# A change to a kernel

A Trainium2 kernel in raw Bass. Each change is traced through the code before it is run; then its result is given, and at the end why.

## The inputs

From the reference program:

~~~python
D_MODEL = 2048
BATCH = 1
SEQ = 256
DEPTH = 2
N_MIXERS = 2
N_POOL_LAYERS = (DEPTH + 1) // 2
N_DSA_LAYERS = DEPTH // 2
POOL_WINDOWS = (2, 4, 8, 16)
N_POOL_GROUPS = 4
POOL_GROUP = D_MODEL // N_POOL_GROUPS
HEAD_DIM = 128
N_HEADS = D_MODEL // HEAD_DIM
N_KV_HEADS = 4
KV_GROUP = N_HEADS // N_KV_HEADS
IDX_HEADS = 16
IDX_DIM = 128
INDEX_TOPK = 256
Q_BLOCK = 128
ROPE_THETA = 500000.0
ROT_DIM = HEAD_DIM // 4
Q_COLS = N_HEADS * HEAD_DIM
K_COLS = N_KV_HEADS * HEAD_DIM
V_COLS = N_KV_HEADS * HEAD_DIM
IQ_COLS = IDX_HEADS * IDX_DIM
IK_COLS = IDX_DIM
IW_COLS = IDX_HEADS
DSA_IN = Q_COLS + K_COLS + V_COLS + IQ_COLS + IK_COLS + IW_COLS
N_MEM = 256
XATTN_HEADS = 4
XATTN_DIM = 128
XATTN_WIDTH = XATTN_HEADS * XATTN_DIM
D_FF = ((8 * D_MODEL + 3 * 256 - 1) // (3 * 256)) * 256
NORM_EPS = 1e-6
kernel_name = "hybrid_pool_dsa_memxattn_block"
_drawn_inputs = setup_inputs
def setup_inputs(seed: int = 0) -> dict:
    key = jax.random.key(seed)
    ks = jax.random.split(key, 16)
    f32 = jnp.float32
    D = D_MODEL
    x = jax.random.normal(ks[0], (BATCH, SEQ, D), f32)
    mem = jax.random.normal(ks[1], (BATCH, N_MEM, D), f32)
    offset = jax.random.randint(ks[2], (BATCH, 1), 0, 4096, dtype=jnp.int32)
    positions = (offset + jnp.arange(SEQ, dtype=jnp.int32)[None, :]).astype(jnp.int32)
    norm_gains = 1.0 + 0.02 * jax.random.normal(ks[3], (DEPTH, 6, D), f32)
    mem_norm = 1.0 + 0.02 * jax.random.normal(ks[4], (D,), f32)
    pool_w = jax.random.normal(ks[5], (N_POOL_LAYERS, N_POOL_GROUPS, POOL_GROUP, POOL_GROUP), f32) * POOL_GROUP ** -0.5
    pool_scale = 1.0 + 0.02 * jax.random.normal(ks[6], (N_POOL_LAYERS, D), f32)
    dsa_w_in = jax.random.normal(ks[7], (N_DSA_LAYERS, D, DSA_IN), f32) * D ** -0.5
    dsa_w_out = jax.random.normal(ks[8], (N_DSA_LAYERS, Q_COLS, D), f32) * Q_COLS ** -0.5
    xattn_wq = jax.random.normal(ks[9], (DEPTH, D, XATTN_WIDTH), f32) * D ** -0.5
    xattn_wkv = jax.random.normal(ks[10], (DEPTH, D, 2 * XATTN_WIDTH), f32) * D ** -0.5
    xattn_wo = jax.random.normal(ks[11], (DEPTH, XATTN_WIDTH, D), f32) * XATTN_WIDTH ** -0.5
    ffn_w_gate_up = jax.random.normal(ks[12], (DEPTH, D, 2 * D_FF), f32) * D ** -0.5
    ffn_w_down = jax.random.normal(ks[13], (DEPTH, D_FF, D), f32) * D_FF ** -0.5
    return {"x": x, "mem": mem, "positions": positions, "norm_gains": norm_gains,
            "mem_norm": mem_norm, "pool_w": pool_w, "pool_scale": pool_scale,
            "dsa_w_in": dsa_w_in, "dsa_w_out": dsa_w_out, "xattn_wq": xattn_wq,
            "xattn_wkv": xattn_wkv, "xattn_wo": xattn_wo,
            "ffn_w_gate_up": ffn_w_gate_up, "ffn_w_down": ffn_w_down}
def setup_inputs(seed=0):
    import zlib
    import numpy as np
    out = dict(_drawn_inputs(seed))
    spreads = {}
    factors = {}
    for name, (base, spread) in spreads.items():
        noise = np.random.default_rng([zlib.crc32(name.encode()), seed]).standard_normal(out[name].shape)
        drawn = base * np.exp(spread * noise) if base else spread * noise
        out[name] = __import__('jax').numpy.asarray(drawn.astype(out[name].dtype))
    for name, factor in factors.items():
        out[name] = (out[name] * factor).astype(out[name].dtype)
    return out
~~~

## The kernel

This version passes the check below. Parts that the changes do not touch are left out, as marked.

~~~python
import numpy as np
import concourse.bass as bass
from concourse import mybir
from contextlib import ExitStack
F32 = mybir.dt.float32
F32R = mybir.dt.float32r
I32 = mybir.dt.int32
ALU = mybir.AluOpType
ACT = mybir.ActivationFunctionType
AX_X = mybir.AxisListType.X
P = 128
T = 256
HALVES = T // P
D = 2048
C = D // P
D_FF = 5632
CF = D_FF // P
LAYERS = 2
POOL_WINDOWS = (2, 4, 8, 16)
REACH = P + max(POOL_WINDOWS)
HEADS, KV_HEADS, IDX_HEADS, X_HEADS = 16, 4, 16, 4
# ... lines 22 to 24 left out
SCALE = float(P) ** -0.5
# ... lines 26 to 31 left out
AHEAD = 4
LAG = 1
MEM_PARTS = C // 2
BANKS = 4
FULL = C // 2
PAIR = 2
DOWN = CF // 2
GLU_GROUPS = D_FF // (2 * P)
OUT_GROUPS = C // BANKS
IDX_UNITS = C // 4
UNITS = (4 * FULL + OUT_GROUPS * PAIR + LAYERS * (FULL + OUT_GROUPS * PAIR + GLU_GROUPS * FULL + OUT_GROUPS * DOWN)
         + IDX_UNITS + 10 * FULL + OUT_GROUPS * FULL)
N_GAINS = 6 * LAYERS + 2
MEM_GAIN, POOL_SCALE = 6 * LAYERS, 6 * LAYERS + 1
# ... lines 46 to 54 left out
class Plan:
    def __init__(self):
        self.place, self.start, self.end, self.units, self.norm = {}, {}, {}, 0, {}
        self.in_set, self.last, self.pending, self.sum_before = [0, 0], 1, {}, {}
# ... lines 59 to 61 left out
        self.group(("mem_keys", 0), FULL)
        self.sum_squares("mem")
        self.turn(("means", 0))
        self.group(("mem_values", 0), FULL)
        self.turn(("means", 1))
        for g in range(OUT_GROUPS):
            self.group(("pool", g), PAIR)
        self.group(("mem_values", 1), FULL)
        self.sum_squares("mixed0")
        self.group(("cross_q", 0), FULL)
        self.sum_squares("before_cross0")
        self.group(("mem_keys", 1), FULL)
        self.cross(0)
        self.ffn(0)
        self.group("idx", IDX_UNITS)
        self.sum_squares("before_mix1")
        for name in SPARSE:
            self.group(name, FULL)
            for _, turn in BESIDE.get(name, ()):
                self.turn(turn, beside=True)
        for g in range(1, OUT_GROUPS):
            self.group(("att_out", g), FULL)
        self.sum_squares("mixed1")
        self.group(("cross_q", 1), FULL)
# ... lines 86 to 88 left out
        assert self.units == UNITS
    def _put(self, name, beside=False):
        which = 1 - self.last
        self.place[name] = which, self.in_set[which]
# ... lines 93 to 96 left out
        if self.last in self.pending:
            self.sum_before[name] = self.pending.pop(self.last)
    def group(self, name, units):
# ... lines 100 to 102 left out
        self.end[name] = self.units
# ... lines 104 to 107 left out
    def sum_squares(self, name):
        self.norm[name] = 1 - self.last, len(self.norm)
        self.set_before[name] = self.in_set[1 - self.last]
        self.pending[1 - self.last] = name
    def cross(self, l):
        self._put(("cross", l), beside=l == 0)
        for g in range(OUT_GROUPS):
            self.group(("cross_out", l, g), PAIR)
        self.sum_squares(f"crossed{l}")
    def ffn(self, l):
        self.group(("glu", l, 0), FULL)
        self.sum_squares(f"before_ffn{l}")
        for g in range(1, GLU_GROUPS):
            self.group(("glu", l, g), FULL)
        for g in range(OUT_GROUPS):
            self.group(("down", l, g), DOWN)
        self.sum_squares(f"ffn{l}")
SPARSE = tuple(("iq", g) for g in range(4)) + ("keys", "values") + tuple(("q", g) for g in range(4)) + (("att_out", 0),)
BESIDE = {
    ("iq", 0): ((4, ("weights", 0)),),
    ("iq", 1): ((5, ("logits", 0)),), ("iq", 2): ((5, ("logits", 1)),), ("iq", 3): ((5, ("logits", 2)),),
    "keys": ((5, ("logits", 3)),), ("q", 1): ((5, ("scores", 0)),),
# ... lines 130 to 133 left out
SUMS = ("mem", "before_cross0", "before_ffn0", "before_mix1", "before_cross1", "before_ffn1")
ROW_SUMS = ("mem", "before_ffn0", "before_mix1", "before_ffn1", "mixed0", "crossed0", "ffn0", "mixed1", "crossed1", "ffn1")
TOKEN_SUMS = ("mem", "before_cross0", "before_mix1", "before_cross1")
Y_ADDED = OUT_GROUPS - 1
Y_SQUARED = OUT_GROUPS - 1 + BANKS
# ... lines 139 to 141 left out
MIXED = ("mixed0", "crossed0", "ffn0", "mixed1", "crossed1", "ffn1")
# ... lines 143 to 148 left out
def hybrid_trunk(nc, xT, x_tokens, memT, positions, averages, vectors, constants, weights, outT, kv_store):
    plan = Plan()
    place_of, start, end, norm = plan.place, plan.start, plan.end, plan.norm
    ctx = ExitStack()
    with ctx:
        at = [(nc.sbuf_base + 31) // 32 * 32]
        def place(name, shape, dt, offset=None):
            size = int(np.prod(shape[1:])) * 4
            if offset is None:
                offset = at[0]
                at[0] += (size + 31) // 32 * 32
            return nc.alloc_sbuf_tensor_at(name, shape, dt, offset=offset)
        def sem(name):
            return ctx.enter_context(nc.semaphore(name))
        K = 1024
        h = place("h", [P, C, T], F32)
        x_at = at[0]
        X = place("X", [P, C, 2 * T], F32R)
# ... lines 167 to 177 left out
        vec = place("vec", [P, N_GAINS, C], F32)
# ... lines 179 to 181 left out
        rstd_pre = place("rstd_pre", [P, T + HALVES], F32)
        rstd_mem = place("rstd_mem", [P, T + HALVES], F32)
        hsum = place("hsum", [P, T], F32)
        cos = place("cos", [ROT, T], F32)
# ... lines 186 to 192 stand in the diff
        total = place("total", [P, 8], F32)
        rtotal = place("rtotal", [P, 8], F32)
        top8 = place("top8", [P, HALVES, 8], F32)
# ... lines 196 to 199 left out
        y_mix = place("y_mix", [P, C, T], F32, base + 64 * K)
        y_ffn = place("y_ffn", [P, C, T], F32, x_at + 16 * K)
        kv = place("kv", [P, 2, BANKS, T], F32, base + 80 * K)
        XM = place("XM", [P, C, 2 * T], F32R, base)
        kv1 = place("kv1", [P, 2, BANKS, T], F32, base + 32 * K)
        average = place("average", [P, len(POOL_WINDOWS), REACH + P], F32, base + 40 * K)
        mem = place("mem", [P, C, T], F32, base + 48 * K)
# ... lines 207 to 216 left out
        keys = place("keys", [P, KV_HEADS, T], F32, base + 8 * K)
# ... lines 218 to 228 left out
        ps = ctx.enter_context(nc.psum_tensor("ps", [P, 2 * BANKS, 2 * T], F32))
# ... lines 230 to 238 left out
        def over(row, n):
            return row.unsqueeze(1).to_broadcast([row.shape[0], n, T])
# ... lines 241 to 253 left out
        std_ready = sem("std_ready")
# ... lines 255 to 265 left out
        npeak_ready = sem("npeak_ready")
# ... lines 267 to 273 left out
        rstd_ready = sem("rstd_ready")
# ... lines 275 to 295 left out
        def filled(eng, name):
            if name in end:
                eng.wait_ge(units_used, end[name])
            else:
                eng.wait_ge(psum_filled, plan.filled[name])
# ... lines 301 to 306 left out
        def _(sp):
# ... lines 308 to 318 left out
            with sp.Fori(1, UNITS // RING - 1) as i:
# ... lines 320 to 322 left out
            for n in range(4):
                sp.wait_ge(h_ready, C * (len(MIXED) - 1) + 4 * n + 4)
# ... lines 325 to 327 left out
        def _(pool):
            def add_square(n, c):
                pool.wait_ge(h_squared, C * n + c + 1)
                if c == 0:
                    nc.gpsimd.tensor_copy(hsum[:, :], sq[:, 0, :]).then_inc(h_added, 1)
                else:
                    pool.wait_ge(h_added, C * n + c)
                    nc.gpsimd.tensor_tensor(hsum[:, :], hsum[:, :], sq[:, c % BANKS, :], ALU.add).then_inc(h_added, 1)
            for c in range(C):
                add_square(0, c)
            for m, name in enumerate(MIXED):
                pool.wait_ge(rstd_ready, norm[name][1] + 1)
                y = y_ffn if name.startswith("ffn") else y_mix
                for c in range(DVE_SCALES, C + DVE_SCALES + POOL_LEAD):
                    if c < C:
                        nc.gpsimd.tensor_tensor(y[:, c, :], y[:, c, :], rstd_post[:, :], ALU.mult).then_inc(y_scaled, 1)
                    done = c - DVE_SCALES - POOL_LEAD
                    if m + 1 < len(SUMS) and done >= 0:
                        if done == 0:
                            pool.wait_ge(ss_ready, norm[SUMS[m]][1] + 1)
                        add_square(m + 1, done)
        @block.scalar
        def _(act):
            seen = Seen(act)
            split = [0]
# ... lines 353 to 360 left out
            def split_until(n):
                while split[0] < min(n, UNITS):
                    split_hi(split[0] // RING * RING, split[0] % RING)
                    split[0] += 1
# ... lines 365 to 371 left out
            def low_out(name, n=BANKS):
                filled(act, name)
                low_free()
                last_low[0] = name
                nc.scalar.activation(low[:, 0:n, :], banks(name)[:, 0:n, T:2 * T], ACT.Copy).then_inc(low_ready, 1)
            def root(name):
                which, n = norm[name]
                act.wait_ge(ss_ready, n + 1)
                if n:
                    act.wait_ge(rstd_ready, n)
                cols = slice(0 if name in ROW_SUMS else T, T + HALVES if name in TOKEN_SUMS else T)
# ... lines 383 to 389 stand in the diff
                    if g > 2:
                        act.wait_ge(y_added, m * Y_ADDED + g - 2)
                    nc.scalar.activation((sq if g > 1 else squares)[:, :, :], y[:, BANKS * (g - 1):BANKS * g, :], ACT.Square).then_inc(y_squared, 1)
                if g < OUT_GROUPS - 1:
                    if gain is None:
                        low_out(group)
                    else:
                        filled(act, group)
                        low_free()
                        last_low[0] = group
                        for b in range(BANKS):
                            ins = nc.scalar.activation(low[:, b, :], banks(group)[:, b, T:2 * T], ACT.Copy, scale=scale(b))
# ... lines 402 to 404 left out
                    elif not name.startswith("crossed"):
# ... lines 406 to 408 left out
                last_low[0] = group
                for b in range(BANKS):
                    if b < BANKS - 1:
                        seen.next(bank_filled)
                    else:
                        filled(act, group)
                    nc.scalar.activation(low[:, b, :], banks(group)[:, b, T:2 * T], ACT.Copy, scale=scale(b)).then_inc(low_ready, 1)
                    if b == 0:
                        square_group()
                    if b == 1:
                        act.wait_ge(y_added, m * Y_ADDED + OUT_GROUPS - 2)
                    for done in ([], [0], [1, 2], [3])[b]:
                        if done < BANKS - 1:
                            act.wait_ge(y_ready, m * (BANKS - 1) + done + 1)
                        else:
                            read_out(act, group)
                        nc.scalar.activation(sq[:, done, :], y[:, BANKS * g + done, :], ACT.Square).then_inc(y_squared, 1)
            def square_h(src, name, c):
# ... lines 427 to 440 stand in the diff
            act.wait_ge(consts_in, 32)
            load_table(ACT.Sqrt)
            for c in range(C):
                if c % 2 == 0:
                    act.wait_ge(mem_in[c // 2], 16)
                nc.scalar.activation(XM[:, c, 0:T], mem[:, c, :], ACT.Copy,
                                     scale=vec[:, MEM_GAIN, c:c + 1]).then_inc(x_hi_ready, 1)
                square_h(mem[:, c, :], "mem", c)
                if c % 2:
                    split_until(c // 2 + 1 if c // 2 < AHEAD else split[0] + 1)
            act.dma_start(h[:, :, :], xT).then_inc(x_in, 16)
            act.wait_ge(x_squared, HALVES)
            nc.scalar.activation(x_rstd[:, 1, :], x_rstd[:, 0, :], ACT.Sqrt, scale=1.0 / D, bias=const("eps")).then_inc(x_std_ready, 1)
            def means_out(n):
                filled(act, ("means", n))
                for c in range(8 * n, 8 * n + 8):
                    nc.scalar.activation(X[:, c, 0:T], means_at(c), ACT.Copy, scale=vec[:, 0, c:c + 1]).then_inc(x_hi_ready, 1)
            split_until(end["mem_keys", 0] + 2)
            low_out(("mem_keys", 0))
            root("mem")
            split_until(end["mem_keys", 0] + AHEAD)
            means_out(0)
            def memory_values(l):
                filled(act, ("mem_values", l))
                act.wait_ge(rstd_ready, 1)
                for th in range(HALVES):
                    ins = nc.scalar.activation((kv, kv1)[l][:, 1, 2 * th:2 * th + 2, :],
                                               banks(("mem_values", l))[:, th, :].rearrange("p (a t) -> p a t", a=2),
                                               ACT.Copy, scale=rstd_mem[:, T + th:T + th + 1])
                ins.then_inc(read_signal(("mem_values", l)), 1)
            split_until(end["mem_values", 0] + AHEAD)
# ... lines 472 to 475 left out
                nc.scalar.activation(table[:, :], red[:, n, :], ACT.Sin).then_inc(rope_ready, 1)
            for g in range(OUT_GROUPS):
# ... lines 478 to 490 stand in the diff
                    nc.scalar.activation(xpT[:, hd, :, :], banks(name)[:, hd, :].rearrange("p (m t) -> p m t", m=2),
                                         ACT.Copy).then_inc(head_T, 1)
# ... lines 493 to 495 left out
                for hd in range(X_HEADS):
                    seen.next(npeak_ready)
# ... lines 498 to 504 stand in the diff
                    split_until(end["mem_keys", 1])
                for hd in range(X_HEADS):
                    head_T_out(hd)
                if l == 0:
                    split_until(end["mem_keys", 1] + 2)
# ... lines 510 to 512 left out
                if l == 0:
                    split_until(end["mem_keys", 1] + AHEAD)
                    low_out(("mem_keys", 1))
                for g in range(OUT_GROUPS):
                    output_group(y_mix, f"crossed{l}", ("cross_out", l, g), g)
                root(f"crossed{l}")
                split_until(end["cross_out", l, OUT_GROUPS - 1] + AHEAD)
                residual(6 * l + 4, f"before_ffn{l}")
            def ffn(l):
                def glu(i, g):
                    which, n = place_of["glu", l, g]
                    before, m = place_of["glu", l, g - 1] if g else place_of["cross_out", l, OUT_GROUPS - 1]
                    act.wait_ge(units_used, i * (2 * FULL) + end["glu", l, g])
# ... lines 526 to 531 left out
                for g in range(2):
                    split_until(end["glu", l, g] + AHEAD)
# ... lines 534 to 537 left out
                with act.Fori(0, GLU_GROUPS // 2 - 1) as i:
                    for k in range(2):
                        for j in range(FULL):
                            split_hi(i * (2 * FULL) + split[0], FULL * k + j)
                        glu(i, 2 + k)
                split[0] += (GLU_GROUPS - 2) * FULL
                last_low[0] = "glu", l, GLU_GROUPS - 1
                for g in range(OUT_GROUPS):
                    if g == OUT_GROUPS - 1:
                        seen.count["bank_filled"] = seen.count.get("bank_filled", 0) + BANKS - 1
                    output_group(y_ffn, f"ffn{l}", ("down", l, g), g)
                root(f"ffn{l}")
                split_until(end["down", l, OUT_GROUPS - 1] + AHEAD)
            cross_attention(0)
            act.wait_ge(mem_keys_out, 2)
            read_out(act, ("mem_values", 1))
# ... lines 554 to 560 stand in the diff
            filled(act, "idx")
            low_free()
            last_low[0] = "idx"
            nc.scalar.activation(low[:, 0, :], banks("idx")[:, 0, T:2 * T], ACT.Copy)
            nc.scalar.activation(low[0:IDX_HEADS, 1, :], banks("idx")[0:IDX_HEADS, 1, T:2 * T], ACT.Copy).then_inc(low_ready, 1)
            def sparse_turn(name):
# ... lines 567 to 569 left out
                if what == "logits":
# ... lines 571 to 573 left out
                    nc.scalar.activation(masked[:, :, :], banks(name)[:, :, 0:KEYS], ACT.Relu, scale=SCALE).then_inc(read_signal(name), 1)
                elif what == "scores":
                    seen.next(npeak_ready)
                    for i in range(HALVES * BANKS):
# ... lines 578 to 586 stand in the diff
                else:
                    filled(act, name)
                    nc.scalar.activation(attended[:, BANKS * g:BANKS * g + BANKS, 0:T], banks(name)[:, :, 0:T], ACT.Copy).then_inc(att_hi_ready, 1)
            for name in SPARSE:
                for unit, turn in BESIDE.get(name, ()):
                    split_until(start[name] + unit + AHEAD)
                    sparse_turn(turn)
                if name == "values":
                    load_table(ACT.Exp)
                    split_until(end["values"] + AHEAD)
                    filled(act, "values")
                    act.wait_ge(rstd_ready, norm["before_mix1"][1] + 1)
                    for th in range(HALVES):
                        ins = nc.scalar.activation(values[:, th, :], banks("values")[:, th, :], ACT.Copy,
                                                   scale=rstd_pre[:, T + th:T + th + 1])
                    ins.then_inc(read_signal("values"), 1)
                elif name != ("att_out", 0):
                    split_until(end[name] + AHEAD)
                    low_out(name)
            for g in range(OUT_GROUPS):
                output_group(y_mix, "mixed1", ("att_out", g), g)
            root("mixed1")
            split_until(end["att_out", OUT_GROUPS - 1] + AHEAD)
            residual(6 + 2, "before_cross1")
# ... lines 611 to 613 left out
        def _(dve):
            seen = Seen(dve)
            split = [0]
            v = nc.vector
            def step(ins):
                ins.then_inc(dve_step, 1)
                seen.next(dve_step)
# ... lines 621 to 624 left out
            def split_until(n):
                while split[0] < min(n, UNITS):
                    split_lo(split[0] // RING * RING, split[0] % RING)
                    split[0] += 1
# ... lines 629 to 632 left out
            def one_over_root(name, out):
                n = norm[name][1]
                cols = slice(0 if name in ROW_SUMS else T, T + HALVES if name in TOKEN_SUMS else T)
                dve.wait_ge(std_ready, n + 1)
                v.reciprocal(out[:, cols], std[:, cols]).then_inc(rstd_ready, 1)
                dve.wait_ge(rstd_ready, n + 1)
            def x_low(src, gain, c, out, wait=1, signal=x_ready):
                if wait:
                    seen.next(x_hi_ready, wait)
# ... lines 642 to 648 stand in the diff
                    c = BANKS * g + b
                    if gain is None:
                        return v.tensor_tensor(y[:, c, :], out[:, b, 0:T], low[:, b, :], ALU.add)
                    return v.scalar_tensor_tensor(y[:, c, :], out[:, b, 0:T], vec[:, gain, c:c + 1], low[:, b, :], ALU.mult, ALU.add)
# ... lines 653 to 657 left out
                if not per_bank:
                    if gain is None:
                        add_low(y[:, BANKS * g:BANKS * g + BANKS, :], group)
                    else:
# ... lines 662 to 664 left out
                        ins.then_inc(read_signal(group), 1)
                        read_out(dve, group)
# ... lines 667 to 669 left out
                for b in range(BANKS):
                    seen.next(low_ready)
                    add_bank(b).then_inc(y_ready if b < BANKS - 1 else read_signal(group), 1)
                    if b == 0:
                        add_squares()
                    if b == BANKS - 2:
                        step(v.tensor_tensor(squares[:, 0:2, :], squares[:, 0:2, :], squares[:, 2:4, :], ALU.add))
                        v.tensor_tensor(squares[:, 0, :], squares[:, 0, :], squares[:, 1, :], ALU.add).then_inc(y_added, 1)
                        seen.next(y_added)
# ... lines 679 to 685 stand in the diff
                    if c < DVE_SCALES:
                        step(v.tensor_tensor(y[:, c, :], y[:, c, :], rstd_post[:, :], ALU.mult))
                    else:
                        seen.next(y_scaled)
                    v.scalar_tensor_tensor(h[:, c, :], y[:, c, :], vec[:, gain, c:c + 1], h[:, c, :],
                                           ALU.mult, ALU.add).then_inc(h_ready, 1)
                    if next_gain is None:
                        continue
                    if c:
                        dve.wait_ge(h_ready, done + c)
                        x_low(h[:, c - 1, :], next_gain, c - 1, X)
# ... lines 697 to 704 stand in the diff
                step(v.tensor_tensor(dst, dst, over(sin[:, :], n), ALU.mult))
                step(v.tensor_tensor(src, src, over(cos[:, :], n), ALU.mult))
                v.tensor_tensor(src, src, dst, ALU.add).then_inc(q_ready, 1)
                seen.next(q_ready)
            dve.wait_ge(consts_in, 32)
            for c in range(C):
# ... lines 711 to 713 left out
                if c % 2:
                    split_until(c // 2 + 1 if c // 2 < AHEAD else split[0] + 1)
                if c in (C - 5, C - 1):
                    th = c // (C - 1)
                    dve.wait_ge(x_tok_in[th], 16)
                    v.tensor_tensor_reduce(x_square[:, th, :], x_tok[:, th, :], x_tok[:, th, :], 1.0, 0.0,
                                           ALU.mult, ALU.add, x_rstd[:, 0, th:th + 1]).then_inc(x_squared, 1)
            dve.wait_ge(x_std_ready, 1)
            step(v.reciprocal(x_rstd[:, 2, :], x_rstd[:, 1, :]))
            for th in range(HALVES):
                v.tensor_scalar(x_tok[:, th, :], x_tok[:, th, :], x_rstd[:, 2, th:th + 1], None, ALU.mult).then_inc(x_normed, 1)
            def rotary_angles():
                dve.wait_ge(pos_in, 16)
                step(v.tensor_copy(pos_f[:, :], pos_i[:, :]))
                step(v.tensor_scalar(ang[:, :], pos_f[:, :], const("inv")[0:ROT, :], None, ALU.mult))
                for n, quarter in enumerate((0.25, 0.0)):
                    r = red[:, n, :]
                    step(v.tensor_scalar(turns_[:, :], ang[:, :], float(1 / (2 * np.pi)), quarter, ALU.mult, ALU.add))
                    step(v.tensor_scalar(turns_[:, :], turns_[:, :], ROUND, None, ALU.add))
                    step(v.tensor_scalar(turns_[:, :], turns_[:, :], -ROUND, None, ALU.add))
                    step(v.scalar_tensor_tensor(r, turns_[:, :], -TWO_PI_A, ang[:, :], ALU.mult, ALU.add))
                    step(v.scalar_tensor_tensor(r, turns_[:, :], -TWO_PI_B, r, ALU.mult, ALU.add))
                    step(v.scalar_tensor_tensor(r, turns_[:, :], -TWO_PI_C, r, ALU.mult, ALU.add))
                    if quarter:
                        step(v.tensor_scalar(r, r, float(np.pi / 2), PI_BELOW, ALU.add, ALU.min))
                    else:
                        step(v.tensor_scalar(r, r, PI_BELOW, None, ALU.min))
                    step(v.tensor_scalar(r, r, -PI_BELOW, None, ALU.max))
                v.tensor_scalar(red[:, 1, :], red[:, 1, :], const("sign")[0:ROT, :], None, ALU.mult).then_inc(ang_ready, 1)
            def memory_keys(l):
                keys_out = (kv, kv1)[l][:, 0, :, :]
                add_low(keys_out, ("mem_keys", l))
                if l == 0:
                    one_over_root("mem", rstd_mem)
                v.tensor_tensor(keys_out, keys_out, over(rstd_mem[:, 0:T], BANKS), ALU.mult).then_inc(mem_keys_out, 1)
# ... lines 749 to 751 left out
            split_until(end["mem_keys", 0] + 2)
            memory_keys(0)
            split_until(end["mem_keys", 0] + AHEAD)
            means_out(0)
            split_until(start["mem_values", 0] + 7)
            rotary_angles()
            split_until(end["mem_values", 0] + AHEAD)
            means_out(1)
            dve.wait_ge(x_in, 16)
# ... lines 761 to 767 stand in the diff
                    ins = v.tensor_scalar(p(i), p(i), rtotal[:, i:i + 1], None, ALU.mult)
# ... lines 769 to 781 stand in the diff
                def head_peak(hd):
# ... lines 783 to 789 stand in the diff
                for hd in range(X_HEADS):
                    head_peak(hd)
                    if hd:
                        head_probs(hd - 1)
                head_probs(X_HEADS - 1)
                if l == 0:
                    split_until(end["mem_keys", 1] + 2)
# ... lines 797 to 799 left out
                                    ALU.subtract).then_inc(att_ready if hd < X_HEADS - 1 else read_signal(name), 1)
                if l == 0:
                    split_until(end["mem_keys", 1] + AHEAD)
# ... lines 803 to 809 stand in the diff
                    which, n = place_of["glu", l, g]
                    out = bank_set(which)
                    dve.wait_ge(low_ready, i * 2 + (low_before + g + 1))
# ... lines 813 to 816 left out
                    v.tensor_tensor(gu[:, :, :], gu[:, :, :], over(rstd_pre[:, 0:T], BANKS), ALU.mult).then_inc(gu_scaled, 1)
                    dve.wait_ge(gu_scaled, i * 2 + (l * GLU_GROUPS + g + 1))
                    dve.wait_ge(silu_ready, i * 2 + (l * GLU_GROUPS + g + 1))
                    v.tensor_tensor(hid[:, :, :], act_gate[:, :, :], gu[:, 2:4, :], ALU.mult).then_inc(hid_ready, 1)
# ... lines 821 to 824 left out
                for g in range(2):
                    split_until(end["glu", l, g] + AHEAD)
                    if g == 0:
                        one_over_root(f"before_ffn{l}", rstd_pre)
                    glu(0, g)
                with dve.Fori(0, GLU_GROUPS // 2 - 1) as i:
                    for k in range(2):
                        for j in range(FULL):
                            split_lo(i * (2 * FULL) + split[0], FULL * k + j)
                        glu(i, 2 + k)
                split[0] += (GLU_GROUPS - 2) * FULL
                seen.count["low_ready"] += GLU_GROUPS
                dve.wait_ge(hidden_ready, (l + 1) * GLU_GROUPS)
                for g in range(OUT_GROUPS):
# ... lines 839 to 845 stand in the diff
            step(v.tensor_tensor(ik[:, :], banks("idx")[:, 0, 0:T], low[:, 0, :], ALU.add))
            v.tensor_tensor(iw_rows[:, :], banks("idx")[0:IDX_HEADS, 1, 0:T], low[0:IDX_HEADS, 1, :],
                            ALU.add).then_inc(read_signal("idx"), 1)
            read_out(dve, "idx")
            step(v.tensor_tensor(ik[:, :], ik[:, :], rstd_pre[:, 0:T], ALU.mult))
            rotate(ik[:, :].unsqueeze(1), 1)
# ... lines 852 to 858 stand in the diff
                    step(v.max(top8[:, th, :], work[:, cols]))
                    step(v.match_replace(work[:, cols], top8[:, th, :], work[:, cols], TAKEN))
            def sparse_turn(name):
                what, g = name
                if what == "weights":
                    filled(dve, name)
                    for th in range(HALVES):
                        ins = v.tensor_scalar(iw[:, th, :], banks(name)[:, th, 0:IDX_HEADS], rstd_pre[:, T + th:T + th + 1], IW_SCALE,
# ... lines 867 to 872 stand in the diff
                        for th, cols in enumerate((slice(0, P), slice(P, KEYS))):
                            hd = BANKS * g + b
                            ins = v.scalar_tensor_tensor(score[:, cols], masked[:, b, cols], iw[:, th, hd:hd + 1], score[:, cols],
                                                         ALU.mult, ALU.add)
# ... lines 877 to 879 left out
                            else:
                                step(ins)
                elif what == "scores":
                    filled(dve, name)
                    for i in range(HALVES * BANKS):
                        b, th = divmod(i, HALVES)
                        cols = slice(0, P) if th == 0 else slice(P, KEYS)
                        ins = v.tensor_tensor_reduce(masked[:, b, cols], banks(name)[:, b, cols], mask[:, cols], 1.0, TAKEN,
# ... lines 888 to 898 stand in the diff
                    v.tensor_tensor(out[:, :, T:2 * T], banks(name)[:, :, 0:T], out[:, :, 0:T].bitcast(F32),
                                    ALU.subtract).then_inc(read_signal(name), 1)
            step(v.memset(score[:, :], 0.0))
            for name in SPARSE:
                for unit, turn in BESIDE.get(name, ()):
                    split_until(start[name] + unit + AHEAD)
                    sparse_turn(turn)
                if name == "values":
                    step(v.tensor_tensor(work[:, :], score[:, :], causal, ALU.add))
                    for _ in range(TOPK // 8):
                        split_until(split[0] + 1)
                        take_8()
                    step(v.tensor_scalar(mask[:, :], work[:, :], TAKEN_BELOW, NEG, ALU.is_gt, ALU.mult))
                    step(v.tensor_tensor(mask[:, :], mask[:, :], causal, ALU.add))
                elif name == "keys":
                    heads_out(keys, name)
                elif name[0] in ("iq", "q"):
                    heads_out(quad[name[1] % 2], name)
            for g in range(OUT_GROUPS):
                output_group(y_mix, "mixed1", ("att_out", g), g)
            residual(y_mix, "mixed1", 6 + 1, 6 + 2)
            cross_attention(1)
            ffn(1)
            residual(y_ffn, "ffn1", 6 + 5)
        @block.tensor
        def _(pe):
# ... lines 925 to 930 left out
            def sum_squares(name):
                which, n = norm[name]
                out = bank_set(which)[:, BANKS - 1, :]
                if plan.set_before[name]:
                    pe.wait_ge(set_read[which], plan.set_before[name])
                if name in MIXED:
                    m = MIXED.index(name)
                    for b in range(BANKS):
# ... lines 939 to 941 left out
                        pe.wait_ge(y_squared, m * Y_SQUARED + OUT_GROUPS + b)
                        ins = mm(out[:, 0:T], ones, sq[:, b, :], start=b == 0, stop=b == BANKS - 1)
                else:
                    pe.wait_ge(h_added, (SUMS.index(name) + 1) * C)
# ... lines 946 to 951 left out
            def group(name, units, x, x_wait=None, i=0, unit_step=0, between={}, bank_by_bank=False):
                set_free(name, i)
                out, u0 = banks(name), start[name]
                def product(j, kk, b):
                    k, slot = 2 * j + kk, (u0 + j) % RING
                    if k == 0 and b == BANKS - 1 and name in plan.sum_before:
                        pe.wait_ge(std_ready, norm[plan.sum_before[name]][1] + 1)
# ... lines 959 to 985 left out
            def named(name, x, x_wait=None, **more):
                group(name, end[name] - start[name], x, x_wait, **more)
# ... lines 988 to 995 left out
            def token_group(name, x, between={}):
                set_free(name)
                for j in range(FULL):
# ... lines 999 to 1002 left out
                    for kk in range(2):
                        k = 2 * j + kk
                        w = slice(kk * BANKS * P, (kk + 1) * BANKS * P)
                        ins = tokens_product(lambda th: banks(name)[:, th, :], x(k), w_hi[:, u % RING, w], w_lo[:, u % RING, w],
                                             k == 0, k == C - 1)
# ... lines 1008 to 1016 left out
            def means(n):
# ... lines 1018 to 1022 left out
                for c in range(8 * n, 8 * n + 8):
                    if c == 8 * n + 6 and name in plan.sum_before:
                        pe.wait_ge(std_ready, norm[plan.sum_before[name]][1] + 1)
# ... lines 1026 to 1041 left out
            for g in range(OUT_GROUPS):
                named(("pool", g), lambda k: X[:, BANKS * g + k, :], lambda k: mean_there(BANKS * g + k),
                      bank_by_bank=g == OUT_GROUPS - 1)
            token_group(("mem_values", 1), in_XM, {2: lambda: sum_squares("mixed0")})
            def cross_attention(l):
                name = "cross", l
                out = banks(name)
                def scores():
                    set_free(name)
                    read_out(pe, ("cross_q", l))
                    if l:
                        pe.wait_ge(kv_loaded, 16)
                    else:
                        pe.wait_ge(mem_keys_out, 1)
                    for hd in range(X_HEADS):
                        for th in range(HALVES):
                            ins = mm(out[:, hd, th * T:th * T + T], xq[:, hd, th * P:th * P + P], kv[:, 0, hd, :], start=True, stop=True)
                        ins.then_inc(head_filled, 1)
                def transposed(hd):
                    pe.wait_ge(probs_ready, probs_before[l] + hd + 1)
                    for m in range(2):
# ... lines 1063 to 1072 left out
                named(("cross_q", l), in_X, next_x)
                sum_squares(f"before_cross{l}")
# ... lines 1075 to 1087 left out
                for g in range(OUT_GROUPS):
                    named(("cross_out", l, g), in_X, attention_there if g == 0 else None, bank_by_bank=g == OUT_GROUPS - 1)
                sum_squares(f"crossed{l}")
            def ffn(l):
# ... lines 1092 to 1094 left out
                with pe.Fori(0, GLU_GROUPS // 2 - 1) as i:
                    for k in range(2):
                        group(("glu", l, 2 + k), FULL, in_X, i=i, unit_step=2 * FULL)
# ... lines 1098 to 1100 left out
                with pe.Fori(0, OUT_GROUPS // 2) as i:
                    for k in range(2):
                        group(("down", l, k), DOWN, lambda c: hidden[:, c, :], hidden_there if k == 0 else None,
# ... lines 1104 to 1107 left out
            set_free("idx")
            out = banks("idx")
            for j in range(IDX_UNITS):
                u = start["idx"] + j
                pe.wait_ge(lo_ready, u + 1)
                for kk in range(4):
# ... lines 1114 to 1117 left out
                    mm(out[:, 0, T:2 * T], w_lo[:, u % RING, w], X[:, k, 0:T], start=False, stop=k == C - 1)
                    w = slice(kk * 2 * P + P, kk * 2 * P + P + IDX_HEADS)
                    mm(out[0:IDX_HEADS, 1, :], w_hi[:, u % RING, w], X[:, k, :], start=k == 0, stop=False)
                    ins = mm(out[0:IDX_HEADS, 1, T:2 * T], w_lo[:, u % RING, w], X[:, k, 0:T], start=False, stop=k == C - 1)
                ins.then_inc(units_used, 1)
            sum_squares("before_mix1")
# ... lines 1124 to 1130 left out
            def sparse_turn(name):
# ... lines 1132 to 1140 left out
                elif what == "scores":
                    query_key(name, quad[g % 2], keys[:, g, :])
# ... lines 1143 to 1173 left out
            for g in range(1, OUT_GROUPS):
                named(("att_out", g), in_attended, bank_by_bank=g == OUT_GROUPS - 1)
# ... lines 1176 to 1181 left out
def kernel(**inputs):
# ... lines 1183 to 1187 left out
    q, k, v, iq, ik, iw = (w_in[:, x:y] for x, y in zip(edges, edges[1:]))
    W = BANKS * P
    stream = np.empty((UNITS, P, UNIT), np.float32)
    plan = Plan()
    for name, n in plan.weights:
        at = plan.start[name]
        kind, l, g = (tuple(name) if isinstance(name, tuple) else (name,)) + (None,) * (3 - (len(name) if isinstance(name, tuple) else 1))
        cols = lambda w, g: w[:, g * W:(g + 1) * W]
        if kind == "idx":
            both = np.concatenate([ik, iw, np.zeros((D, 2 * P - P - IDX_HEADS), np.float32)], 1)
# ... lines 1198 to 1205 left out
        elif kind == "cross_q":
            w = a["xattn_wq"][l]
        elif kind == "cross_out":
# ... lines 1209 to 1219 left out
        elif kind == "keys":
# ... lines 1221 to 1226 left out
    def by_feature(x):
        return np.ascontiguousarray(x.T.reshape(C, P, x.shape[0]).transpose(1, 0, 2))
    gains = np.concatenate([a["norm_gains"].reshape(6 * LAYERS, D), a["mem_norm"][None], a["pool_scale"]])
    vectors = np.ascontiguousarray(gains.reshape(N_GAINS, C, P).transpose(2, 0, 1))
# ... lines 1231 to 1254 left out
    out = nc.dram_tensor("outT", (P, C, T), F32, kind="ExternalOutput").ap()
# ... lines 1256 to 1260 left out
~~~

## The check

Each version is built for the chip and then run in the instruction-level simulator with its race detector on. The run must end, and the outputs must be finite and agree with the reference within bounds. A version can fail by a data race, a semaphore race, a deadlock, NaN or inf, wrong values, a read of memory that it has not written, or a refusal by the build. The simulator fills memory that was never written with NaN and refuses most reads of bytes that still belong to an earlier tile.

## Change 1, to the kernel above

~~~diff
--- before.py
+++ after.py
@@ -186,7 +186,7 @@
         sin = place("sin", [ROT, T], F32)
         iw = place("iw", [P, HALVES, IDX_HEADS], F32)
         x_rstd = place("x_rstd", [P, 3, HALVES], F32)
-        cross_scale = place("cross_scale", [P, 2, HALVES], F32)
+        query_scale = place("query_scale", [P, 2, HALVES], F32)
         warm = place("warm", [P, 32], F32)
         peak = place("peak", [P, 8], F32)
         npeak = place("npeak", [P, 8], F32)
@@ -383,7 +383,8 @@
                 nc.scalar.activation(std[:, cols], bank_set(which)[:, BANKS - 1, cols], ACT.Sqrt,
                                      scale=1.0 / D, bias=const("eps")).then_inc(std_ready, 1)
             def output_group(y, name, group, g, gain=None):
-                split_until(end[group] + (AHEAD if g < OUT_GROUPS - 1 else 2))
+                short = end[group] - start[group] == PAIR
+                split_until(end[group] + (AHEAD if g < OUT_GROUPS - 1 - short else 2))
                 scale = lambda b: 1.0 if gain is None else vec[:, gain, BANKS * g + b:BANKS * g + b + 1]
                 m = MIXED.index(name)
                 def square_group():
@@ -427,14 +428,14 @@
                 if c >= BANKS:
                     act.wait_ge(h_added, C * SUMS.index(name) + c - BANKS + 1)
                 nc.scalar.activation(sq[:, c % BANKS, :], src, ACT.Square).then_inc(h_squared, 1)
-            def residual(gain, name, lag=LAG + 1, until=UNITS):
+            def residual(gain, name, split_after=range(LAG + 1, C // 2)):
                 for c in range(C):
                     seen.next(h_ready)
                     nc.scalar.activation(X[:, c, 0:T], h[:, c, :], ACT.Copy,
                                          scale=vec[:, gain, c:c + 1]).then_inc(x_hi_ready, 1)
                     square_h(h[:, c, :], name, c)
-                    if c % 2 and c // 2 >= lag:
-                        split_until(min(split[0] + 1, until))
+                    if c % 2 and c // 2 in split_after:
+                        split_until(split[0] + 1)
             act.dma_start(vec[:, :, :], vectors).then_inc(consts_in, 16)
             act.dma_start(consts[:, :], constants).then_inc(consts_in, 16)
             act.dma_start(pos_i[:, :], positions.to_broadcast([ROT, T])).then_inc(pos_in, 16)
@@ -478,13 +479,14 @@
                 output_group(y_mix, "mixed0", ("pool", g), g, POOL_SCALE)
             split_until(start["mem_values", 1] + 6)
             root("mixed0")
-            residual(2, "before_cross0", 0)
+            residual(2, "before_cross0", range(C // 2))
             memory_values(1)
             def cross_attention(l):
-                split_until(end["cross_q", l] + AHEAD)
+                split_until(end["cross_q", l] + 2)
+                low_out(("cross_q", l))
                 root(f"before_cross{l}")
                 load_table(ACT.Exp)
-                low_out(("cross_q", l))
+                split_until(end["cross_q", l] + AHEAD)
                 name = ("cross", l)
                 def head_T_out(hd):
                     act.wait_ge(head_filled, l * len(CROSS) + CROSS.index(("T", hd)) + 1)
@@ -498,7 +500,7 @@
                     for th in range(HALVES):
                         i = HALVES * hd + th
                         ins = nc.scalar.activation(xp[:, hd, th, :], banks(name)[:, hd, th * T:(th + 1) * T], ACT.Exp,
-                                                   scale=cross_scale[:, 0, th:th + 1], bias=npeak[:, i:i + 1],
+                                                   scale=query_scale[:, 0, th:th + 1], bias=npeak[:, i:i + 1],
                                                    accum_out=total[:, i:i + 1])
                     ins.then_inc(exp_ready, 1)
                 if l == 0:
@@ -554,7 +556,7 @@
             act.dma_start(kv_store, kv1[:, :, :, :]).then_inc(kv_stored, 16)
             act.wait_ge(kv_stored, 16)
             ffn(0)
-            residual(6, "before_mix1", until=end["idx"])
+            residual(6, "before_mix1", (3, 5))
             act.dma_start(kv[:, :, :, :], kv_store).then_inc(kv_loaded, 16)
             split_until(end["idx"] + AHEAD)
             root("before_mix1")
@@ -578,9 +580,12 @@
                         b, th = divmod(i, HALVES)
                         cols = slice(0, P) if th == 0 else slice(P, KEYS)
                         ins = nc.scalar.activation(probs[:, b, cols], masked[:, b, cols], ACT.Exp,
-                                                   scale=SCALE, bias=npeak[:, i:i + 1], accum_out=total[:, i:i + 1])
+                                                   scale=query_scale[:, 0, th:th + 1], bias=npeak[:, i:i + 1],
+                                                   accum_out=total[:, i:i + 1])
                         if i % BANKS == BANKS - 1:
                             ins.then_inc(exp_ready, 1)
+                            if g < 3:
+                                split_until(split[0] + 1)
                 elif what == "T":
                     filled(act, name)
                     nc.scalar.activation(probsT[:, :, :], banks(name)[:, :, 0:KEYS], ACT.Copy).then_inc(read_signal(name), 1)
@@ -642,7 +647,8 @@
                 v.scalar_tensor_tensor(out[:, c, T:2 * T], src, vec[:, gain, c:c + 1],
                                        out[:, c, 0:T].bitcast(F32), ALU.mult, ALU.subtract).then_inc(signal, 1)
             def output_group(y, name, group, g, gain=None):
-                split_until(end[group] + (AHEAD if g < OUT_GROUPS - 1 else 2))
+                short = end[group] - start[group] == PAIR
+                split_until(end[group] + (AHEAD if g < OUT_GROUPS - 1 - short else 0 if short and g == OUT_GROUPS - 1 else 2))
                 per_bank = g == OUT_GROUPS - 1
                 out = banks(group)
                 def add_bank(b):
@@ -679,7 +685,7 @@
                 seen.next(y_ready, BANKS - 1)
                 read_out(dve, group)
                 seen.next(y_squared, BANKS)
-            def residual(y, name, gain, next_gain=None, lag=LAG, until=UNITS):
+            def residual(y, name, gain, next_gain=None, split_after=range(LAG, C // 2)):
                 one_over_root(name, rstd_post)
                 done = MIXED.index(name) * C
                 for c in range(C):
@@ -697,8 +703,8 @@
                     if c == C - 1:
                         dve.wait_ge(h_ready, done + C)
                         x_low(h[:, c, :], next_gain, c, X)
-                    if c % 2 and c // 2 >= lag:
-                        split_until(min(split[0] + 1, until))
+                    if c % 2 and c // 2 in split_after:
+                        split_until(split[0] + 1)
             def rotate(q, n):
                 src, dst = q[0:ROT], swap[:, 0:n, :]
                 step(v.stream_shuffle(dst, src, [(r + ROT // 2) % ROT for r in range(ROT)]))
@@ -761,7 +767,10 @@
             for g in range(OUT_GROUPS):
                 output_group(y_mix, "mixed0", ("pool", g), g, POOL_SCALE)
             split_until(start["mem_values", 1] + 6)
-            residual(y_mix, "mixed0", 1, 2, 1)
+            residual(y_mix, "mixed0", 1, 2, range(1, C // 2))
+            def query_scales():
+                step(v.tensor_scalar(query_scale[:, 0, :], rstd_pre[:, T:T + HALVES], SCALE, None, ALU.mult))
+                step(v.tensor_scalar(query_scale[:, 1, :], rstd_pre[:, T:T + HALVES], -SCALE, None, ALU.mult))
             def normalise(p, i, n, signal):
                 step(v.reciprocal(rtotal[:, i:i + n], total[:, i:i + n]))
                 for i in range(i, i + n):
@@ -769,13 +778,13 @@
                 ins.then_inc(signal, 1)
                 seen.next(signal)
             def cross_attention(l):
-                split_until(end["cross_q", l] + AHEAD)
-                one_over_root(f"before_cross{l}", rstd_pre)
-                step(v.tensor_scalar(cross_scale[:, 0, :], rstd_pre[:, T:T + HALVES], SCALE, None, ALU.mult))
-                step(v.tensor_scalar(cross_scale[:, 1, :], rstd_pre[:, T:T + HALVES], -SCALE, None, ALU.mult))
+                split_until(end["cross_q", l] + 2)
                 seen.next(low_ready)
                 name = "cross_q", l
                 v.tensor_tensor(xq[:, :, :], banks(name)[:, :, 0:T], low[:, :, :], ALU.add).then_inc(read_signal(name), 1)
+                one_over_root(f"before_cross{l}", rstd_pre)
+                query_scales()
+                split_until(end["cross_q", l] + AHEAD)
                 name = "cross", l
                 def order(what, hd):
                     return l * len(CROSS) + CROSS.index((what, hd)) + 1
@@ -783,7 +792,7 @@
                     i = HALVES * hd
                     dve.wait_ge(head_filled, order("s", hd))
                     step(v.reduce_max(peak[:, i:i + HALVES], banks(name)[:, hd, :].rearrange("p (t m) -> p t m", t=HALVES), AX_X))
-                    v.tensor_tensor(npeak[:, i:i + HALVES], peak[:, i:i + HALVES], cross_scale[:, 1, :], ALU.mult).then_inc(npeak_ready, 1)
+                    v.tensor_tensor(npeak[:, i:i + HALVES], peak[:, i:i + HALVES], query_scale[:, 1, :], ALU.mult).then_inc(npeak_ready, 1)
                 def head_probs(hd):
                     seen.next(exp_ready)
                     normalise(lambda i: xp[:, i // HALVES, i % HALVES, :], HALVES * hd, HALVES, probs_ready)
@@ -803,7 +812,8 @@
                     memory_keys(1)
                 for g in range(OUT_GROUPS):
                     output_group(y_mix, f"crossed{l}", ("cross_out", l, g), g)
-                residual(y_mix, f"crossed{l}", 6 * l + 3, 6 * l + 4)
+                split_until(end["cross_out", l, OUT_GROUPS - 1] + 1)
+                residual(y_mix, f"crossed{l}", 6 * l + 3, 6 * l + 4, range(C // 2))
             def ffn(l):
                 low_before = seen.count["low_ready"]
                 def glu(i, g):
@@ -839,7 +849,7 @@
                     output_group(y_ffn, f"ffn{l}", ("down", l, g), g)
             cross_attention(0)
             ffn(0)
-            residual(y_ffn, "ffn0", 5, 6, until=end["idx"])
+            residual(y_ffn, "ffn0", 5, 6, (1, 2, 4, 6))
             split_until(end["idx"] + AHEAD)
             one_over_root("before_mix1", rstd_pre)
             seen.next(low_ready)
@@ -852,7 +862,9 @@
             def heads_out(q, name):
                 split_until(end[name] + AHEAD)
                 add_low(q[:, :, :], name)
-                step(v.tensor_tensor(q[:, :, :], q[:, :, :], over(rstd_pre[:, 0:T], BANKS), ALU.mult))
+                if name == "keys":
+                    step(v.tensor_tensor(q[:, :, :], q[:, :, :], over(rstd_pre[:, 0:T], BANKS), ALU.mult))
+                split_until(split[0] + 1)
                 rotate(q, BANKS)
             def take_8():
                 for th, cols in enumerate((slice(0, P), slice(P, KEYS))):
@@ -867,6 +879,9 @@
                                               ALU.mult, ALU.mult)
                     ins.then_inc(read_signal(name), 1)
                     read_out(dve, name)
+                    for th in range(HALVES):
+                        step(v.tensor_scalar(iw[:, th, :], iw[:, th, :], rstd_pre[:, T + th:T + th + 1], None, ALU.mult))
+                    query_scales()
                 elif what == "logits":
                     read_out(dve, name)
                     for b in range(BANKS):
@@ -888,11 +903,15 @@
                                                      ALU.add, ALU.max, peak[:, i:i + 1])
                     ins.then_inc(read_signal(name), 1)
                     read_out(dve, name)
-                    v.tensor_scalar(npeak[:, :], peak[:, :], -SCALE, None, ALU.mult).then_inc(npeak_ready, 1)
+                    v.tensor_tensor(npeak[:, :].rearrange("p (b t) -> p b t", b=BANKS), peak[:, :].rearrange("p (b t) -> p b t", b=BANKS),
+                                    query_scale[:, 1, :].unsqueeze(1).to_broadcast([P, BANKS, HALVES]),
+                                    ALU.mult).then_inc(npeak_ready, 1)
                     for half in range(2):
                         seen.next(exp_ready)
                         normalise(lambda i: probs[:, i // HALVES, slice(0, P) if i % HALVES == 0 else slice(P, KEYS)],
                                   half * BANKS, BANKS, probs_ready)
+                        if g < 3:
+                            split_until(split[0] + 1)
                 elif what == "o":
                     seen.next(att_hi_ready)
                     out = attended[:, BANKS * g:BANKS * g + BANKS]
~~~

### Trace

1. The diff in order.
- `cross_scale` becomes `query_scale`, same `[P, 2, HALVES]`.
- ACT `output_group` gives short groups 2 units ahead from g = 2.
- ACT `residual` takes `split_after` and drops the cap `until`.
- ACT `cross_attention` runs `low_out` before `root`.
- The Exp scale is renamed. ffn0's residual splits after (3, 5).
- Sparse Exp uses `query_scale`, with added splits for g < 3.
- DVE `output_group`, `residual` and `cross_attention` are altered likewise, and `query_scales` is new.
- `crossed` gets a split before its residual. ffn0 splits after (1, 2, 4, 6).
- `heads_out` multiplies by `rstd_pre` only for keys and adds a split.
- `weights` multiplies `iw` again. `npeak` becomes a broadcast product, and `scores` gains splits.

2. Who writes `query_scale` before each Exp? In cross attention, `one_over_root` waits for `rstd_ready`, then `query_scales()` runs two `step`s, each waited on. `head_peak` later increments `npeak_ready`, and ACT does `seen.next(npeak_ready)` before Exp. In the sparse layer the writer is the `weights` turn, beside `("iq", 0)`, ahead of scores 0. `TOKEN_SUMS` contains `before_mix1`, so columns T and T+1 of `rstd_pre` exist. That read is fed.

3. Can a rewrite overtake an ACT read? The sparse rewrite follows cross attention 0, where DVE took `exp_ready` for all four heads. The rewrite in cross attention 1 follows the sparse scores, where DVE took `exp_ready` twice per group. Both rewrites are ordered.

4. Do the removed multiplications change the values? Query groups now hold q without its token factor. Rotation is linear. A query token is the partition of the score banks, so `query_scale[:, 0, th:th + 1]` supplies rstd·SCALE per row, and `npeak` = -peak·rstd·SCALE matches it. Since rstd is positive, the maximum is preserved. For the indexer, ReLU commutes with a positive factor: `iw` gets rstd·IW_SCALE, then rstd again for iq. Keys retain their multiplication, and `ik` still has its own. The constants `NEG` and `TAKEN` are in lines left out; the printed lines only make the additive mask scale by rstd too. The algebra agrees.

5. Layout of the new `npeak`: i = 2b + th from `divmod(i, HALVES)`. `"p (b t) -> p b t"` with b = 4 gives that order; the scale view is `[P, 2]` unsqueezed to `[P, 4, 2]`. i = 0 takes th 0 and i = 7 takes b 3, th 1. All are fp32 SBUF operands on VectorE starting at partition 0, so the quadrant warning is not met.

6. Same-engine hazards. The Trainium skill's page on VectorE warns that its DRAIN does not protect a read-after-write. For iq, `rotate` now reads q after `add_low` with only a split between. Does `add_low` wait for its write? Its body is left out, but its old next line also read q at once, and `memory_keys(1)` multiplies `keys_out` in place immediately after it. No new dependence is placed on it. In `weights`, `read_out(dve, name)` stands before the second `iw` product, and that product uses `step`. Partitions 32 to 127 of quad come from `add_low`, ahead of `q_ready`. This closes to the same wait as before.

7. Cross attention order. ACT: split to end+2, `low_out(cross_q)`, `root`, Exp table, split to end+4. DVE: split to end+2, `low_ready`, xq, then `one_over_root`. `root` needs `ss_ready`, from PE's `sum_squares` straight after cross_q, which needs `h_added` and the earlier reads of its bank set. The next group, mem_keys 1, waits for `std_ready` at k = 0, b = 3, which ACT gives without further splits. For l = 1 PE waits for cross_q's read, which DVE now gives earlier. There is no circle.

8. Ring capacity. RING's line is left out; UNITS = 716 = 4·179 and AHEAD = 4 make 4 the strict case: splitting unit u needs `units_used` ≥ u-3. Short groups: g = 2 reaches end+2, which covers all of g = 3, so DVE's +0 there withholds nothing. After pool 3, DVE goes to start+6 of mem_values 1; unit start+5 needs two units used, whose lo parts are split earlier in that same call. That closes.

9. The crossed residual. DVE splits unit E (E = end of cross_out 3) beforehand, then one per odd c: c = 1 gives E+1, c = 7 gives E+4 (needs glu unit 0, X 0 and 1), c = 15 gives E+8 (needs glu unit 4, X 8 and 9; x_low has reached 15). ACT starts at E+4: c = 5 splits E+4 and needs unit E used, whose lo half is ready. c = 15 splits E+9, needing unit E+5, whose lo DVE made at c = 9. No circle.

10. The ffn0 residual without its cap. S = start of idx. ACT already has S..S+3; at c = 7 it splits S+4, needing idx unit 0: X 0 to 3 and lo of S. DVE entered with S and S+1 split. At c = 11 ACT splits S+5, needing X 0 to 7. DVE: c = 3 is S+2, c = 5 is S+3, c = 9 is S+4 (x_low to 8), c = 13 is S+5 (x_low to 12). Each needed X comes earlier in program order.

11. Added sparse splits. For scores 0 at unit 5 of q1, both engines stand at start+9. The two extra splits need units 5 and 6 of q1, and `("q", 1)` holds no further turn, so PE can supply them while DVE normalises. In `heads_out` the extra split reaches end+5, needing one unit of the next group. For iq0 to iq3 and keys, the turn occupying the next set has already been read by DVE and ACT. Is q3 different, since it needs att_out 0 unit 0? That needs attended heads 0 and 1 and no q3-dependent turn ahead of it. The schedule of q2, q3 and att_out 0 is in lines 130 to 133, left out, so this remains a residual deadlock risk without shown evidence.

12. The extra unit after keys shifts the `take_8` splits by at most one. TOPK's line is left out; no printed line shows the margin exhausted.

13. Weighing: values, races and operands close. The riskiest new access is sparse Exp reading `query_scale`, closed by `seen.next(npeak_ready)`. The only open danger is a split wait turning circular around q3 or `take_8`, which the printed lines do not establish. The forecast is a pass, with deadlock next.

Verdict before the run: it passes the check (chance of passing: 80 in 100).

### Result

The version failed with a data race.

~~~text
PsumBankConflict: PSUM bank conflict (core 0): PE WRITE(ps) and the earlier Activation READ(ps) both use PSUM bank 7, partitions 0-31, and nothing orders them: the earlier instruction is Activation instruction #860 and engine PE is only synchronized with Activation instructions through #859.
Prior Instruction I-2205 : ACT Activation wait:S[rstd_ready]>=8 out=[dt.float32@std_62_set+256:[[258, 128], [1, 2]]] in=[dt.float32@ps_set+3840:[[4096, 128], [1, 2]], dt.float32@consts_59_set+642:[[643, 128], [1, 1]], 0.00048828125, 0] func=ActivationFunctionType.Sqrt  update:S[std_ready]++1
Current Instruction I-10190 :  PE Matmult out=[dt.float32@ps_set+3584:[[4096, 128], [1, 256]]] in=[dt.float32@kv_81_set+768:[[2048, 128], [1, 256]], dt.float32@xq_92_set+768:[[1024, 128], [1, 128]]] start_tensor_calc=True stop_tensor_calc=True tile_size=(128, 128) tile_position=(0, 0) 
~~~

## Trying a fix

PE's matmul of `kv[:, 0, 3, :]` and `xq[:, 3, 0:P]` writes bank 7 while nothing orders it behind ACT's Sqrt #860, which reads columns T and T+1 there. The Sqrt waits for `rstd_ready` >= 8; counting `sum_squares` calls makes that `root("before_cross1")`. `scores()` waits for `read_out(pe, ("cross_q", l))`. Formerly DVE gave that read after `one_over_root`, hence after `std_ready`; the change moved the xq `tensor_tensor` in front of `one_over_root`, so PE loses the Sqrt. For l = 0, `mem_keys` 1 stands between and waits through `plan.sum_before`. The repair must order the first write of the sum's bank behind `std_ready`. A PE wait at the last head supplies that and keeps DVE's new order. The l = 0 call gets the same guard; the other printed products already have theirs.

~~~diff
--- before.py
+++ after.py
@@ -1074,4 +1074,6 @@
                         pe.wait_ge(mem_keys_out, 1)
                     for hd in range(X_HEADS):
+                        if hd == X_HEADS - 1:
+                            pe.wait_ge(std_ready, norm[f"before_cross{l}"][1] + 1)
                         for th in range(HALVES):
                             ins = mm(out[:, hd, th * T:th * T + T], xq[:, hd, th * P:th * P + P], kv[:, 0, hd, :], start=True, stop=True)
~~~

The Sqrt's own increment brings `std_ready` to 9, and PE waits for it before either half of head 3. PE has already issued that sum, and `root` needs only `ss_ready` and the earlier `rstd_ready`, so no circle forms; the next increment needs later PE work. For l = 0 the count is already reached. The run had passed the sparse layer's products, so the main risk is a hidden fault in the last layer or wrong values at the end. Chance of passing: 88 in 100.

The patched version passed the check.

The pass confirms the missing order at head 3; the patched version was not run on a chip. The patch cures it, keeps the new order and gives up head 3 of layer 1 starting before the Sqrt ends; for l = 0 the wait is already covered. "so PE loses the Sqrt" omits ACT's swap: with `low_out` after `root`, `low_ready` would still cover it. "the other printed products already have theirs" overreaches: `group` and `means` print one, `idx` uses banks 0 and 1, and `token_group` is partly left out.

## Why change 1 failed

The rule is that a matmul into a bank needs an order behind another engine's last read of the same bank and quadrant, whichever columns are read.

Before change 1 two chains gave that order. ACT ran `root` before `low_out(("cross_q", l))`, so `low_ready` stood for the Sqrt too. DVE ran `one_over_root`, with its `std_ready` wait, before the xq `tensor_tensor` whose increment PE awaits. Either would have been enough; the change turned both round.

A chip could be harmed: the Trainium skill's PSUM page says two engines in one bank and quadrant collide even at different addresses. The th = 1 product would also overwrite the sum.

The trace in hindsight. Step 7 left the gap. It followed the sum's bank only for layer 0: "The next group, mem_keys 1, waits for `std_ready` at k = 0, b = 3". For l = 1 it wrote only that "PE waits for cross_q's read, which DVE now gives earlier", and asked about circular waits. It assumed without checking that the earlier release was harmless.

The printed Plan shows half of the difference: `mem_keys` 1 sits between cross_q 0 and `self.cross(0)`. The Plan's lines after `("cross_q", 1)`, 86 to 88, are left out, but `_put(("cross", l), beside=l == 0)` already treats the layers differently. The wait on `plan.sum_before` is printed in `group` and in `means`. `scores()` has only `set_free`, `read_out` and the kv wait before `mm(out[:, hd, ...])`. Asking what the old order of `root` and `low_out` on ACT, and of `one_over_root` and xq on DVE, protected would have shown the sum's bank unguarded at head 3.

Step 13's statement that races close is therefore false, and so is its sentence that a circular split wait is the only open danger. The deadlock named as the next danger in steps 11 to 13 did not show: the patched version keeps those splits and ran to its end.

To carry over. When an engine's read of a PSUM bank is moved after the instruction whose increment released a later writer, check for every layer which matmul next writes that bank, and whether a wait still covers the moved read.
